# A change to a kernel

A Trainium2 kernel in raw Bass. Each change is traced through the code before it is run; then its result is given, and at the end why.

## The inputs

From the reference program:

~~~python
D_MODEL = 1024
BATCH = 1
SEQ = 256
DEPTH = 1
CTX_LEN = 256
GRID_W = 64
NORM_EPS = 1e-6
SGU_WIDTH = 1024
SGU_GROUPS = 8
SGU_GROUP_DIM = SGU_WIDTH // SGU_GROUPS
CHUNK = 128
TINY_DIM = 64
ATTN_BLOCK = 128
ROPE_BASE = 10000.0
NA_HEADS = 16
NA_HEAD_DIM = 32
NA_WIDTH = NA_HEADS * NA_HEAD_DIM
NA_ROWS = 8
NA_COLS = 16
N_EXPERTS = 64
TOP_K = 8
EXPERT_FF = 256
SHARED_FF = 256
ROUTE_SCALE = 2.5
EXPERT_BLOCK = 128
COL_U = 0
COL_V = COL_U + SGU_WIDTH
COL_TQ = COL_V + SGU_WIDTH
COL_TK = COL_TQ + TINY_DIM
COL_TV = COL_TK + TINY_DIM
COL_NQ = COL_TV + TINY_DIM
COL_NK = COL_NQ + NA_WIDTH
COL_NV = COL_NK + NA_WIDTH
COL_GA = COL_NV + NA_WIDTH
COL_GB = COL_GA + D_MODEL
IN_WIDTH = COL_GB + D_MODEL
DEPTH_2 = 2
HEAD_DIM = 64
SB_HEADS = 8
MOBA_HEADS = 8
SB_WIDTH = SB_HEADS * HEAD_DIM
MOBA_WIDTH = MOBA_HEADS * HEAD_DIM
SB_Q_BLOCK = 128
MOBA_BLOCK = 256
MOBA_TOPK = 3
MOBA_Q_CHUNK = 128
ROPE_THETA = 500000.0
ROPE_DIM = HEAD_DIM // 4
LN_EPS = 1e-5
def setup_inputs(seed=0):
    out = dict(first_inputs(seed))
    for name, value in second_inputs(seed + 1).items():
        if name != "x":
            out[name + "_2"] = value
    return out
def setup_inputs(seed=0):
    import zlib
    import numpy as np
    out = dict(_drawn_inputs(seed))
    spreads = {}
    factors = {'b_in': 4.1, 'sgu_ln_b': 8.0, 'na_rpb': 21.678}
    for name, (base, spread) in spreads.items():
        noise = np.random.default_rng([zlib.crc32(name.encode()), seed]).standard_normal(out[name].shape)
        drawn = base * np.exp(spread * noise) if base else spread * noise
        out[name] = __import__('jax').numpy.asarray(drawn.astype(out[name].dtype))
    for name, factor in factors.items():
        out[name] = (out[name] * factor).astype(out[name].dtype)
    return out
~~~

## The kernel

This version passes the check below. Parts that the changes do not touch are left out, as marked.

~~~python
from contextlib import ExitStack
import numpy as np
import concourse.bass as bass
from concourse import mybir
ALU = mybir.AluOpType
ACT = mybir.ActivationFunctionType
AX_X = mybir.AxisListType.X
F32 = mybir.dt.float32
F32R = mybir.dt.float32r
I32 = mybir.dt.int32
P = 128
D = 1024
S = 256
TT = S // P
KT = D // P
# ... lines 16 to 27 left out
FF = 256
# ... lines 29 to 42 left out
DFF = 2816
FT = DFF // P
ALPHA = (2 * L2) ** 0.25
CHUNK = 512
# ... lines 47 to 64 left out
        at, n = CONST[name]
# ... lines 66 to 96 left out
        self.at = 0
# ... lines 98 to 100 left out
        self.before = {}
        self.in_loop = None
        self.iterations = {}
    def take(self, key, slot=None):
        s = self.slots[self.at % len(self.slots)] if slot is None else slot
        assert key not in self.place, key
        self.place[key] = (s, self.count[s], 0)
        self.before[key] = [self.owner[s]] if self.owner[s] is not None else []
        self.owner[s] = key
        self.count[s] += 1
        self.at += slot is None
        if self.in_loop is not None:
            self.in_loop[1].append(key)
# ... lines 114 to 118 left out
        for key in keys:
# ... lines 120 to 123 left out
        for s, key in first.items():
# ... lines 125 to 131 left out
SCORE_BANKS, TURNED_BANKS, FILL_BANKS = (0, 1), (2, 6), (3, 4, 5)
NA_QUADS = TT * NH // 4
QUAD_BANKS, TURN_BANKS, FILL_BANK = (3, 4, 5, 6), (0, 1), 2
PASSES = ((0, 0), (0, 1), (1, 0))
def plan():
    main, long, hold = Ring([0, 1, 2]), Ring([3, 4, 5, 6]), Ring([7])
# ... lines 138 to 152 left out
    for g, (r, at) in enumerate(((main, 1), (long, 3), (long, 5), (main, 1))):
# ... lines 154 to 181 left out
    for s in range(NA_QUADS):
        for i in range(4):
            long.take(("ns", s, i), QUAD_BANKS[i])
            main.take(("npT", s, i), TURN_BANKS[i % 2])
        hold.take(("nO", s))
    for t in range(TT):
        hold.take(("nr", t))
        main.take(("nrm", t))
    for i, (name, n) in enumerate(GATES):
        chunk(("win", name, n), (name, n, 1), "w_in", (COL_GA, COL_GB)[i // 2] + n * CHUNK)
        for t in range(TT):
            long.take((name, n, t))
        if i:
            long.take(("row", 2 * i - 2))
            long.take(("row", 2 * i - 1))
    long.take(("row", 6))
    long.take(("row", 7))
    for t in range(TT):
        for n in range(2):
            main.take(("sg", t, n))
    for g in range(4):
        main.take(("oaT", g))
# ... lines 204 to 207 left out
    for t in range(TT):
        for n in range(2):
            long.take(("upa", n, t))
            long.take(("upb", n, t))
    for g in range(4):
        main.take(("mT", g))
    for n in range(2):
        chunk(("wo", n), ("wo", n, 1), "w_out", n * CHUNK)
    for t in range(TT):
        for n in range(2):
            long.take(("wo", n, t))
    for g in range(4):
        main.take(("h2T", g))
    for t in range(TT):
        main.take(("rt", t))
    for f in range(2):
        main.take(("shg", f))
    for t in range(TT):
        main.take(("rk", t))
    main.take(("cnt", 0))
    last_jobs = {s: freed_by[units.owner[s]] for s in units.slots}
    units.at += (2 - units.at) % SLOTS
    for r in (main, long, hold, units):
        r.loop()
    for g in range(4):
        main.take(("l_xT", g))
    for name, at in (("vs", 2), ("qs", 0), ("ks", 1)):
        chunk(("l_in", name), (name, 1), "w_in_2", at * W2)
        for p in range(2):
            long.take((name, p))
    filler = 0
    for p in range(2 * NS):
        for side in range(2):
            main.take(("sc", p, side), SCORE_BANKS[side])
        for i in FILLERS_OF_STEP[p]:
# ... lines 243 to 245 left out
            long.take((name, n, t), FILL_BANKS[filler % 3])
            filler += 1
            if i == FILLERS_OF_STEP[2][0]:
                for name in ("qmT", "kmT"):
                    for t in range(TT):
                        long.take((name, t), FILL_BANKS[filler % 3])
                        filler += 1
            if i == FILLERS_OF_STEP[NS + 1][0]:
                long.take(("sums", 0), FILL_BANKS[filler % 3])
                filler += 1
        if p == NS + 1:
            long.take(("spread", 0), FILL_BANKS[filler % 3])
            filler += 1
        for side in range(2):
            (main, long)[side].take(("wT", p, side), TURNED_BANKS[side])
    long.take(("sums", 1), FILL_BANKS[filler % 3])
    main.take(("spread", 1), TURNED_BANKS[0])
    for b in range(2):
        for t in range(TT):
            hold.take(("o", b, t))
    for name, source in (("bs", "w_branch_sb_2"), ("bm", "w_branch_moba_2")):
        for n in range(2):
            unit((name, n), (name, n, 1), "half", source, n * CHUNK)
    for name in ("bs", "bm"):
        for t in range(TT):
            for n in range(2):
                long.take((name, n, t))
    for g in range(4):
        main.take(("l_mT", g))
    for n in range(2):
        chunk(("l_wo", n), ("l_wo", n, 1), "w_out_2", n * CHUNK)
# ... lines 277 to 284 stand in the diff
    for u, key in enumerate(FFN_UNITS):
# ... lines 286 to 298 stand in the diff
    banks = {**main.place, **long.place, **hold.place}
    return banks, units, freed_by, sources, order, last_jobs
SHIFT_SCALE = (0, 2, 1, 3)
GATES = [(name, n) for name in ("ga", "gb") for n in range(2)]
ROW_OF_CHUNK = [0, 0, 3, 3, 2, 2, 1, 1]
FILL_NAMES = [("qm", 0), ("km", 0), ("vm", 0), ("gs", 0), ("gs", 1), ("gm", 0), ("gm", 1)]
FILLERS = [(name, n, t) for name, n in FILL_NAMES for t in range(TT)]
NEXT_CHUNK = {p: [("l_in", *name, half) for half in range(2)]
              for p, name in ((0, ("vm", 0)), (1, ("gs", 0)), (2, ("gs", 1)), (3, ("gm", 0)), (4, ("gm", 1)))}
NEXT_CHUNK[5] = [("bs", 0), ("bs", 1)]
FILLERS_OF_STEP = ((0, 1, 2), (3, 4, 5), (6, 7), (8, 9), (10, 11), (12, 13))
FFN_UNITS = [("fg", 0), ("fu", 0)]
for _pair in range(1, FT // 2):
    FFN_UNITS += [("fg", _pair), ("fu", _pair), ("fd", _pair - 1)]
FFN_UNITS.append(("fd", FT // 2 - 1))
# ... lines 314 to 320 left out
HIGH_PLACE += [(1, 2, 3, 0, 4, 5)[u % 6] for u in range(len(FFN_UNITS))]
SPLIT_UNITS += FFN_UNITS
# ... lines 323 to 325 left out
    if layer and key in FIRST_UNITS:
        return 4 + FIRST_UNITS.index(key)
    return HIGH_PLACE[SPLIT_UNITS.index(key)]
SPLIT_DURING = [FFN_UNITS[3 * p + 4:3 * p + 7] for p in range(FT // 2)]
LAYER_KEYS = ("l_in", "bs", "bm", "l_wo", "fg", "fu", "fd")
def build(nc, a):
    banks, units, freed_by, sources, order, last_jobs = plan()
    ctx = ExitStack()
    with ctx:
# ... lines 335 to 337 left out
        def sem(name):
            if name not in sems:
                sems[name] = ctx.enter_context(nc.semaphore(name))
            return sems[name]
        all_banks = ctx.enter_context(nc.psum_tensor("bank", [P, 8, CHUNK], F32))
# ... lines 343 to 357 left out
        with nc.sbuf_tensor("split", [P, 22528], F32R) as split, nc.sbuf_tensor("routed", [P, 5888], F32R) as routed:
# ... lines 359 to 370 left out
            def take(self, n):
                self.at += n
                assert self.at <= 320
                return cols[:, self.at - n:self.at]
        cc = Columns()
        c_col = cc.take(2 * KT)
        ada_b = cc.take(2 * KT)
        gain = cc.take(KT)
# ... lines 379 to 381 left out
        sc_col = cc.take(2 * KT)
        mod = cc.take(4 * KT)
        mixA = cc.take(2 * KT)
# ... lines 385 to 401 left out
        hT = area(6144, 2, KT, S)
# ... lines 403 to 454 left out
        silu = area(13312, 2, S)
        fh32 = area(12288, 4, S)
        xs = split[:, 0:2 * KT * S].rearrange("p (w k t) -> p w k t", w=2, k=KT)
# ... lines 458 to 462 left out
        fh = split[:, 10240:10240 + 8 * S].rearrange("p (f w t) -> p f w t", f=4, w=2)
# ... lines 464 to 474 left out
        def bank(key):
            return psum[banks[key][0]]
        def wait_bank(eng, key, it=0):
            b, n, per = banks[key]
            if n or per:
                eng.wait_ge(bank_free[b], n + it * per)
        def wait_full(eng, key, it=0):
            b, n, per = banks[key]
            eng.wait_ge(bank_full[b], n + 1 + it * per)
        def wait_out(eng, key, it=0):
            b, n, per = banks[key]
            eng.wait_ge(bank_free[b], n + 1 + it * per)
        def full(ins, key):
            ins.then_inc(bank_full[banks[key][0]], 1)
        def out(ins, key):
            ins.then_inc(bank_free[banks[key][0]], 1)
# ... lines 491 to 495 left out
        def wait_weights(eng, key, it=0):
# ... lines 497 to 501 left out
        def wait_split(eng, key, it):
            eng.wait_ge(sem("split_ready"), NU * it + SPLIT_UNITS.index(key) + 1)
# ... lines 504 to 508 left out
        def halves(key, cols_, it):
            return [v.rearrange("p (k n) -> p k n", n=cols_) for v in (upper(key, it), lower(key))]
        def wait_used(eng, key, it):
            job = freed_by[key]
            if job[0] == "down":
                eng.wait_ge(sem("down_done"), (FT // 2 - 1) * (it + 1) + job[1] + 1)
            else:
                wait_full(eng, job, it)
# ... lines 517 to 527 left out
        def overflow(eng, most, body, after=None):
# ... lines 529 to 536 left out
        def _(sp):
            def load(key, it=0):
                s = units.place[key][0]
                for before in units.before[key]:
                    back = before[0] == "previous iteration"
                    job = freed_by[before[1] if back else before]
                    if job[0] == "down":
                        sp.wait_ge(sem("down_done"), (FT // 2 - 1) * (it + (0 if back else 1)) + job[1] + 1)
                        sp.sem_inc(sem("slots_freed"), 1)
                        continue
                    if job[0] == "ada_summed":
                        sp.wait_ge(sem(job[0]), job[1])
# ... lines 549 to 652 left out
            for t in range(TT):
                sp.wait_ge(sem("x_new"), 2 * TT * L2 + t + 1)
# ... lines 655 to 706 left out
        def _(pe):
            mm = nc.tensor.matmul
            def turn(dst, src, m=P):
                return nc.tensor.transpose(dst, src, k("ident")[0:m, 0:m])
            def turns(key, pieces_, it=0):
                wait_bank(pe, key, it)
                for j, src in enumerate(pieces_):
                    last = turn(bank(key)[0:src.shape[1], j * P:(j + 1) * P], src)
                full(last, key)
            def turn_pair(key, src, g):
                turns(key, [src[:, t, (2 * g + j) * P:(2 * g + j + 1) * P] for j in range(2) for t in range(TT)])
            def turn_tile(name, src, t, it=0):
                count_ = src.shape[2] // CHUNK
                for half in range(count_):
                    turns(name + (count_ * t + half,), [src[:, t, (4 * half + j) * P:(4 * half + j + 1) * P] for j in range(4)], it)
            def wait_tile(name, t, halves=2, it=0):
                for half in range(halves):
                    wait_out(pe, name + (halves * t + half,), it)
            def token_major(key, left, t, units_, kts, it=0, cols_=CHUNK, done=True):
                wait_bank(pe, key, it)
                n = 0
                for uk in units_:
                    wait_weights(pe, uk, it)
                    wv = w(uk, kts, cols_)
# ... lines 731 to 748 left out
            pe.sem_inc(sem("down_done"), FT // 2 - 1)
# ... lines 750 to 968 left out
            def rows_in(i):
# ... lines 970 to 972 left out
                for j in range(2):
                    for s_ in range(2):
                        kt = 4 * half + 2 * j + s_
# ... lines 976 to 1059 left out
            def products(e, done):
                pe.wait_ge(sem("over_landed"), 48 * done + 48)
                pe.wait_ge(sem("over_vector"), 6 * done + 1)
                for f in range(2):
                    for j in range(2):
                        wv = over_unit(j).rearrange("p (k n) -> p k n", n=FF)
# ... lines 1066 to 1070 left out
                wv = over_unit(2).rearrange("p (k n) -> p k n", n=D)
# ... lines 1072 to 1079 left out
            def token_split(key, left, t, units_, kts, it, between=None):
                wait_bank(pe, key, it)
                n = 0
                for uk in units_:
# ... lines 1084 to 1086 left out
                    wv = halves(uk, CHUNK, it)
# ... lines 1088 to 1104 left out
            for layer in range(L2):
                def input_turn(t):
                    pe.wait_ge(sem("x_new"), t + 1 + 2 * TT * layer)
# ... lines 1108 to 1116 left out
                for name in ("qs", "ks"):
                    for p in range(2):
                        feature_split((name, p), xs, both(("l_in", name)), (2 * p, 2 * p + 1), layer)
# ... lines 1120 to 1122 left out
                def scores(p):
# ... lines 1124 to 1127 left out
                    for j, f in enumerate(fs):
                        for n, (a_, b_) in enumerate(PASSES):
                            for side in range(2):
                                r = slice(side * DH2, (side + 1) * DH2)
                                last = mm(bank(("sc", p, side))[:, j * keys:(j + 1) * keys], q2[r, a_, f, t * P:(t + 1) * P],
                                          k2[r, b_, f, 0:keys], start=(n == 0), stop=(n == 2))
                                if n == 2 and f == fs[-1]:
                                    full(last, ("sc", p, side))
                def weights_turn(p):
                    for side in range(2):
# ... lines 1138 to 1141 left out
                        turns(("wT", p, side), [rw[:, side, j * P:(j + 1) * P] for j in range(4)], layer)
                def weighted_sum(p):
# ... lines 1144 to 1149 left out
                    for j, f in enumerate(fs):
                        for kt in range(t + 1):
                            at = (j * (t + 1) + kt) * P
                            for side in range(2):
                                h = 2 * f + side
                                last = mm(bank(("o", b, t))[side * DH2:(side + 1) * DH2, f * P:(f + 1) * P],
                                          val[:, kt, h * DH2:(h + 1) * DH2], wT_[:, side, at:at + P],
                                          start=(kt == 0), stop=(kt == t))
                    if fs[-1] == 3:
                        last.then_inc(sem("values_summed"), 1)
                def sums_turn(t):
# ... lines 1161 to 1165 left out
                    full(last, ("sums", t))
                def sums_spread(t):
                    wait_out(pe, ("sums", t), layer)
                    wait_bank(pe, ("spread", t), layer)
                    full(mm(bank(("spread", t))[:, :], k("pair")[0:2, :], inverse[0:2, :], start=True, stop=True), ("spread", t))
                def filler(i):
                    name, n, t = FILLERS[i]
                    token_split((name, n, t), xs, t, both(("l_in", name, n)), 4, layer)
                for p in range(2 * NS):
# ... lines 1175 to 1183 left out
                    if p == NS - 1:
                        pe.wait_ge(sem("roped"), 2 * TT * (layer + 1))
                        for which, name in enumerate(("qmT", "kmT")):
                            for t in range(TT):
                                turns((name, t), [qk[:, which, t, j * P:(j + 1) * P] for j in range(4)], layer)
# ... lines 1189 to 1197 left out
                def merged_turn(t):
                    pe.wait_ge(sem("l_merged"), 2 * TT * layer + 2 * (t + 1))
                    turn_tile(("l_mT",), lmg, t, layer)
                for b, (name, left) in enumerate((("bs", oTs), ("bm", oTm))):
                    for t in range(TT):
                        if b == 0:
                            pe.wait_ge(sem("o_left"), TT * layer + t + 1)
                        else:
                            pe.wait_ge(sem("o_right"), TT * layer + t + 1)
                        for n in range(2):
                            token_split((name, n, t), left, t, [(name, n)], 4, layer)
                            if (b, t, n) == (0, 0, 0):
                                sums_spread(1)
# ... lines 1211 to 1228 stand in the diff
                        key = ("fd", n, t)
                        if d == 0:
                            wait_bank(pe, key, layer)
                        for f in range(2):
                            for i, (a_, b_) in enumerate(PASSES):
                                last = mm(bank(key)[:, :], fh[:, (2 * d + f) % 4, a_, t * P:(t + 1) * P],
                                          wv[b_][:, f, n * CHUNK:(n + 1) * CHUNK],
                                          start=(d == 0 and f == 0 and i == 0),
                                          stop=(d == FT // 2 - 1 and f == 1 and i == 2))
                        if d == FT // 2 - 1:
# ... lines 1239 to 1259 stand in the diff
                    down(FT // 2 - 2, t)
                    down(FT // 2 - 1, t)
        @block.scalar
        def _(act):
            A = nc.scalar.activation
            def turned(name, dst, halves=2, it=0, tiles=range(TT)):
                for t in tiles:
                    for half in range(halves):
                        key = name + (halves * t + half,)
                        wait_full(act, key, it)
                        out(A(dst[:, 4 * half:4 * half + 4, t * P:(t + 1) * P],
                              bank(key)[:, :].rearrange("p (a b) -> p a b", b=P), ACT.Copy), key)
            act.wait_ge(sem("cols_landed"), 16)
            act.wait_ge(sem("wide_clear"), 1)
            A(sc_wide[:, :, 0:2], c_col.rearrange("p (k w) -> p k w", w=2), ACT.Silu).then_inc(sem("silu_ready"), 1)
            A(sc_col, c_col, ACT.Silu).then_inc(sem("silu_ready"), 1)
            act.wait_ge(sem("norm_sums"), 1)
            A(small[:, 4:8], small[:, 0:4], ACT.Sqrt).then_inc(sem("norm_roots"), 1)
            for half in range(2):
                for n in SHIFT_SCALE[2 * half:2 * half + 2]:
                    wait_full(act, ("ar", n))
                    out(A(ada_rows[:, n, :], bank(("ar", n))[:, :], ACT.Copy), ("ar", n))
                act.wait_ge(sem("mix_scale"), half + 1)
                for g in (2 * half, 2 * half + 1):
                    wait_full(act, ("cT", g))
                    for j in range(2):
                        ft = 2 * g + j
                        last = A(hT[:, 1, ft, :], bank(("cT", g))[:, j * S:(j + 1) * S], ACT.Identity,
# ... lines 1288 to 1293 left out
            A(nqs[:, 0], nq32, ACT.Copy).then_inc(sem("nq_high"), 1)
            wait_full(act, ("tqT", 0))
            out(A(tT[0:TINY, 0:S], bank(("tqT", 0))[0:TINY, 0:S], ACT.Copy), ("tqT", 0))
            wait_full(act, ("tkT", 0))
            out(A(tT[0:TINY, S:S + CHUNK], bank(("tkT", 0))[0:TINY, :], ACT.Copy), ("tkT", 0))
# ... lines 1299 to 1302 left out
            for t in range(TT):
                wait_full(act, ("tpT", t))
                out(A(prT[:, t, :], bank(("tpT", t))[:, :], ACT.Copy), ("tpT", t))
                wait_full(act, ("tO", t))
                out(A(ttT[0:TINY, t * P:(t + 1) * P], bank(("tO", t))[0:TINY, 0:P], ACT.Copy), ("tO", t))
            for s in range(NA_QUADS + 1):
                if s:
                    for i in range(4):
                        wait_full(act, ("npT", s - 1, i))
                        out(A(na_prT[:, i, :], bank(("npT", s - 1, i))[:, :], ACT.Copy), ("npT", s - 1, i))
# ... lines 1313 to 1317 left out
                if s:
                    t, g = divmod(s - 1, 4)
                    wait_full(act, ("nO", s - 1))
                    out(A(obT[:, g, t * P:(t + 1) * P], bank(("nO", s - 1))[:, 0:P], ACT.Copy), ("nO", s - 1))
            for t in range(TT):
                wait_full(act, ("nr", t))
                out(A(na_r[0:4, t, :], bank(("nr", t))[0:4, :], ACT.Copy), ("nr", t))
            for which, (buf, name) in enumerate(((v_, "v"), (u_, "u"))):
# ... lines 1326 to 1342 left out
            for t in range(TT):
                A(h2s[:, 0, t], h2k[:, t], ACT.Copy).then_inc(sem("h2_high"), 1)
# ... lines 1345 to 1347 left out
            def silus(job, it=0):
                for f in range(2):
                    wait_full(act, (job, f), it)
                    A(act_ff[:, f, :], bank((job, f))[:, 0:S], ACT.Silu).then_inc(sem("silu_done"), 1)
# ... lines 1352 to 1362 left out
            for p in range(PAIRS + 1):
# ... lines 1364 to 1366 left out
                A(sil[:, p % 2, :], hidden_bank[:, 0:FF], ACT.Silu).then_inc(sem("sil_done"), 1)
# ... lines 1368 to 1370 left out
                A(hidT[:, p % 2, :], turn_bank[:, S:2 * S], ACT.Copy).then_inc(sem("hidT_done"), 1)
                for n in range(2):
                    act.wait_ge(sem("down_full"), 2 * p + n + 1)
                    A(ys[:, 0, n * CHUNK:(n + 1) * CHUNK], down_banks[n][:, :], ACT.Copy).then_inc(sem("high_done"), 1)
# ... lines 1375 to 1380 left out
            def high(layer, *key):
                u = SPLIT_UNITS.index(key)
                wait_weights(act, key, layer)
                earlier = [(l, v) for l in range(layer + 1) for v in range(NU) if (l, v) < (layer, u)]
                for l, v in reversed(earlier):
                    if high_place(SPLIT_UNITS[v], l) == high_place(key, layer):
                        wait_used(act, SPLIT_UNITS[v], l)
                        break
                A(upper(key, layer), ring[:, units.place[key][0], :], ACT.Copy).then_inc(sem("high_ready"), 1)
            for key in FIRST_UNITS:
                high(0, *key)
            def silus_over(e, done):
                for f in range(2):
                    act.wait_ge(sem("over_tensor"), 6 * done + 2 + f)
                    A(act_ff[:, f, :], psum[f][:, 0:S], ACT.Silu).then_inc(sem("over_scalar"), 1)
            overflow(act, most, silus_over)
            def turned_high(layer, name, halves_=range(4)):
                for g in halves_:
                    wait_full(act, (name, g), layer)
                    A(xs[:, 0, 4 * (g % 2):4 * (g % 2) + 4, g // 2 * P:(g // 2 + 1) * P],
                      bank((name, g))[:, :].rearrange("p (a b) -> p a b", b=P), ACT.Copy).then_inc(sem("turned_high"), 1)
# ... lines 1402 to 1405 left out
            for layer in range(L2):
# ... lines 1407 to 1409 left out
                for name, dst, scale in (("qs", q2, DH2 ** -0.5), ("ks", k2, 1.0)):
                    for p in range(2):
                        wait_full(act, (name, p), layer)
                        A(dst[:, 0, 2 * p:2 * p + 2, :].rearrange("p a b -> p (a b)"), bank((name, p))[:, :], ACT.Copy,
                          scale=scale).then_inc(sem("heads_high"), 1)
                    for half in range(2):
                        high(layer, "l_in", {"qs": "qm", "ks": "km"}[name], 0, half)
                def gate_out(i):
                    name, n, t = FILLERS[i]
                    if name in ("gs", "gm"):
                        wait_full(act, (name, n, t), layer)
                        out(A(gates[("gs", "gm").index(name)][:, t, n * CHUNK:(n + 1) * CHUNK], bank((name, n, t))[:, :],
                              ACT.Copy), (name, n, t))
                def sums_out(t):
                    wait_full(act, ("sums", t), layer)
                    out(A(inverse[0:2, :], bank(("sums", t))[0:2, :], ACT.Copy), ("sums", t))
                def weights_out(p):
                    for side in range(2):
                        wait_full(act, ("wT", p, side), layer)
                        out(A(wT_[:, side, :], bank(("wT", p, side))[:, :], ACT.Copy), ("wT", p, side))
                def values_out(p):
                    b, t = p // NS, STEPS[p % NS][0]
                    if p % NS in LAST_OF_TILE:
                        act.wait_ge(sem("values_summed"), 2 * TT * layer + TT * b + t + 1)
                        values = bank(("o", b, t))[:, :].rearrange("p (f q) -> p f q", q=P)
                        if b == 0:
                            if t == 0:
                                wait_used(act, ("l_in", "km", 0, 0), layer)
                            A(oTs[:, 0, :, t * P:(t + 1) * P], values, ACT.Copy).then_inc(sem("o_left_high"), 1)
                        else:
                            if t:
                                act.wait_ge(sem("o_right"), TT * layer + t)
                            out(A(o32, values, ACT.Copy), ("o", b, t))
                def values_high(t):
                    act.wait_ge(sem("o_scaled"), TT * layer + t + 1)
                    A(oTm[:, 0, :, t * P:(t + 1) * P], o32, ACT.Copy).then_inc(sem("o_right_high"), 1)
                for p in range(2 * NS):
# ... lines 1447 to 1459 left out
                    else:
                        for side in range(2):
                            act.wait_ge(sem("mb_max"), 2 * NS * layer + 2 * (p - NS) + side + 1)
                            for j, f in enumerate(fs):
# ... lines 1464 to 1470 left out
                    if p == NS - 1:
                        for name, dst in (("qmT", q2), ("kmT", k2)):
                            for t in range(TT):
                                wait_full(act, (name, t), layer)
                                A(dst[:, 0, :, t * P:(t + 1) * P], bank((name, t))[:, :].rearrange("p (f q) -> p f q", q=P),
                                  ACT.Copy).then_inc(sem("heads_high"), 1)
# ... lines 1477 to 1484 left out
                    if p in NEXT_CHUNK:
                        for half in range(2):
                            high(layer, *NEXT_CHUNK[p][half])
# ... lines 1488 to 1491 left out
                values_out(2 * NS - 1)
                high(layer, "bm", 0)
                high(layer, "bm", 1)
                wait_out(act, FILLERS[-1], layer)
                for t in range(TT):
                    for b in range(2):
                        A(gates[b][:, t, :], gates[b][:, t, :], ACT.Sigmoid).then_inc(sem("gates_ready"), 1)
                values_high(1)
                high(layer, "l_wo", 0, 0)
                high(layer, "l_wo", 0, 1)
                turned_high(layer, "l_mT", (0, 1))
# ... lines 1503 to 1522 stand in the diff
                        high(layer, *key)
                    if layer < L2 - 1 and pair >= FT // 2 - 2:
                        high(layer + 1, *FIRST_UNITS[pair - FT // 2 + 2])
                for t in range(TT):
                    act.wait_ge(sem("l_var"), 2 * TT * layer + TT + t + 1)
                    A(lnv[:, 2 + t:3 + t], lnv[:, t:t + 1], ACT.Sqrt).then_inc(sem("l_root"), 1)
                    if layer < L2 - 1:
                        turned_high(layer + 1, "l_xT", (2 * t, 2 * t + 1))
        @block.vector
        def _(dve):
            V = nc.vector
# ... lines 1534 to 1563 left out
            for half in range(2):
                key = ("mod", half)
                fs = slice(4 * half, 4 * half + 4)
                wait_full(dve, key)
                for i in range(2):
                    at = KT * i + 4 * half
# ... lines 1570 to 1576 left out
                step(V.tensor_scalar(a3[:, fs, :], m3[:, KT + 4 * half:KT + 4 * half + 4, :], 1.0, None, ALU.add))
# ... lines 1578 to 1581 left out
                for g in (2 * half, 2 * half + 1):
                    wait_full(dve, ("xT", g))
                    for j in range(2):
                        ft = 2 * g + j
                        last = V.tensor_scalar(hT[:, 0, ft, :], bank(("xT", g))[:, j * S:(j + 1) * S],
# ... lines 1587 to 1634 left out
            V.tensor_tensor(nqs[:, 1], nq32, nqs[:, 0], ALU.subtract).then_inc(sem("nq_low"), 1)
# ... lines 1636 to 1647 left out
            def ada_product(n, into, kt):
                if kt % 4 == 0:
                    wait_weights(dve, ("ada", n, kt // 4))
                wv = w(("ada", n, kt // 4), 4, CHUNK)[:, kt % 4, :]
# ... lines 1652 to 1775 left out
            for t in range(TT):
                dve.wait_ge(sem("h2_high"), t + 1)
                V.tensor_tensor(h2s[:, 1, t], h2k[:, t], h2s[:, 0, t], ALU.subtract).then_inc(sem("h2_low"), 1)
# ... lines 1779 to 1887 left out
            for p in range(PAIRS + 1):
# ... lines 1889 to 1892 left out
                V.scalar_tensor_tensor(out=hid[:, p % 2, :], in0=hidden_bank[:, FF:2 * FF], scalar=slot_w[:, p % 3:p % 3 + 1],
# ... lines 1894 to 1905 left out
                for n in range(2):
                    dve.wait_ge(sem("high_done"), 2 * p + n + 1)
                    V.tensor_tensor(ys[:, 1, n * CHUNK:(n + 1) * CHUNK], down_banks[n][:, :], ys[:, 0, n * CHUNK:(n + 1) * CHUNK],
                                    ALU.subtract).then_inc(sem("low_ready"), 1)
            def low(layer, *key):
                dve.wait_ge(sem("high_ready"), NU * layer + SPLIT_UNITS.index(key) + 1)
                V.tensor_tensor(lower(key), ring[:, units.place[key][0], :], upper(key, layer), ALU.subtract)\
                    .then_inc(sem("split_ready"), 1)
            def turned_low(layer, name, which, halves_=range(4)):
                for g in halves_:
                    dve.wait_ge(sem("turned_high"), 12 * layer + 4 * which + g + 1)
                    at = (slice(None), slice(4 * (g % 2), 4 * (g % 2) + 4), slice(g // 2 * P, (g // 2 + 1) * P))
                    out(V.tensor_tensor(xs[:, 1][at], bank((name, g))[:, :].rearrange("p (a b) -> p a b", b=P),
                                        xs[:, 0][at], ALU.subtract), (name, g))
            low(0, *FIRST_UNITS[0])
            dve.wait_ge(sem("combined"), PAIRS + 1)
            for t in range(TT):
                for n in range(2):
                    c = slice(n * CHUNK, (n + 1) * CHUNK)
# ... lines 1925 to 1927 left out
            def sums(e, done):
# ... lines 1929 to 1932 left out
                for n in range(2):
                    for t in range(TT):
                        c = slice(n * CHUNK, (n + 1) * CHUNK)
# ... lines 1936 to 1949 left out
            def final_norm(t):
# ... lines 1951 to 1953 left out
                V.scalar_tensor_tensor(out=x[:, t, :], in0=x[:, t, :], scalar=small[:, 34 + t:35 + t],
                                       in1=fin_g, op0=ALU.mult, op1=ALU.mult).then_inc(sem("x_new"), 1)
# ... lines 1956 to 1960 left out
            low(0, *FIRST_UNITS[1])
            turned_low(0, "l_xT", 0, (0, 1))
            settle()
            squares(1)
            final_norm(1)
            turned_low(0, "l_xT", 0, (2, 3))
            dve.wait_ge(sem("x_new"), TT)
            for layer in range(L2):
                def layer_norm(jobs, g, b, which):
                    for t in range(TT):
                        for n in range(2):
                            c = slice(n * CHUNK, (n + 1) * CHUNK)
                            wait_full(dve, (jobs, n, t), layer)
                            out(V.scalar_tensor_tensor(out=x[:, t, c], in0=x[:, t, c], scalar=ALPHA,
# ... lines 1975 to 1980 stand in the diff
                        settle()
                        V.tensor_scalar(lnv[:, t:t + 1], lnm[:, 2 * t + 1:2 * t + 2], LN_EPS, None, ALU.add)\
                            .then_inc(sem("l_var"), 1)
                        if which and t and layer < L2 - 1:
                            turned_low(layer + 1, "l_xT", 0, (0, 1))
                        step(V.scalar_tensor_tensor(out=x[:, t, :], in0=x[:, t, :], scalar=lnm[:, 2 * t:2 * t + 1],
                                                    in1=g, op0=ALU.subtract, op1=ALU.mult))
                        dve.wait_ge(sem("l_root"), 2 * TT * layer + TT * which + t + 1)
                        step(V.reciprocal(lnv[:, 2 + t:3 + t], lnv[:, 2 + t:3 + t]))
                        settle()
                        V.scalar_tensor_tensor(out=x[:, t, :], in0=x[:, t, :], scalar=lnv[:, 2 + t:3 + t],
                                               in1=b, op0=ALU.mult, op1=ALU.add).then_inc(sem("x_new"), 1)
                    dve.wait_ge(sem("x_new"), 2 * TT * layer + TT * (which + 2))
                for half in range(2):
                    low(layer, "l_in", "qs", half)
# ... lines 1996 to 1998 left out
                for half in range(2):
                    low(layer, "l_in", "ks", half)
                for i, (name, dst, scale) in enumerate((("qs", q2, DH2 ** -0.5), ("ks", k2, 1.0))):
                    for p in range(2):
                        dve.wait_ge(sem("heads_high"), 8 * layer + 2 * i + p + 1)
                        cut = (slice(None), slice(2 * p, 2 * p + 2))
                        out(V.scalar_tensor_tensor(out=dst[:, 1][cut].rearrange("p a b -> p (a b)"), in0=bank((name, p))[:, :],
                                                   scalar=scale, in1=dst[:, 0][cut].rearrange("p a b -> p (a b)"),
                                                   op0=ALU.mult, op1=ALU.subtract), (name, p))
                    for half in range(2):
                        low(layer, "l_in", ("qm", "km")[i], 0, half)
                def rotate(which, t):
                    v3 = qk[:, which, t, :].rearrange("p (h d) -> p h d", d=DH2)
# ... lines 2012 to 2016 left out
                    for j, (src, name) in enumerate(((x1, "pcos"), (x2, "psin"), (x2, "pcos"), (x1, "psin"))):
                        step(V.tensor_tensor(tmp[j], src, table(name), ALU.mult))
                    settle()
                    step(V.tensor_tensor(x1, tmp[0], tmp[1], ALU.subtract))
                    V.tensor_tensor(x2, tmp[2], tmp[3], ALU.add).then_inc(sem("roped"), 1)
                def filler_out(i):
                    name, n, t = FILLERS[i]
                    key = (name, n, t)
                    if name in ("qm", "km", "vm"):
# ... lines 2026 to 2028 left out
                        else:
                            which = ("qm", "km").index(name)
                            out(V.tensor_scalar(qk[:, which, t, :], bank(key)[:, :], (DH2 ** -0.5, 1.0)[which], None,
                                                ALU.mult), key)
                            wait_out(dve, key, layer)
                            rotate(which, t)
                def heads_of(ap, nh):
                    return ap.rearrange("p (h k) -> p h k", h=nh)
                def stick_b(p, side):
# ... lines 2038 to 2049 left out
                    for j in range(nh):
                        back = slice((j + 1) * keys - 1, j * keys - 1 if j else None, -1)
                        step(V.tensor_tensor_scan(r_[:, back], e_[:, back], k("zeros")[:, 0:keys], 0.0, ALU.add, ALU.add))
                    settle()
                    out(V.tensor_tensor(r_, z, r_, ALU.subtract), ("sc", p, side))
# ... lines 2055 to 2082 left out
                def values_low(b, t):
                    cut = (slice(None), slice(None), slice(t * P, (t + 1) * P))
                    if b == 0:
                        dve.wait_ge(sem("o_left_high"), TT * layer + t + 1)
                        out(V.tensor_tensor(oTs[:, 1][cut], bank(("o", 0, t))[:, :].rearrange("p (f q) -> p f q", q=P),
                                            oTs[:, 0][cut], ALU.subtract), ("o", 0, t))
                        wait_out(dve, ("o", 0, t), layer)
                        dve.sem_inc(sem("o_left"), 1)
                    else:
                        dve.wait_ge(sem("o_right_high"), TT * layer + t + 1)
                        V.tensor_tensor(oTm[:, 1][cut], o32, oTm[:, 0][cut], ALU.subtract).then_inc(sem("o_right"), 1)
                def heads_low():
                    for i, (name, dst) in enumerate((("qmT", q2), ("kmT", k2))):
                        for t in range(TT):
                            dve.wait_ge(sem("heads_high"), 8 * layer + 4 + 2 * i + t + 1)
                            out(V.tensor_tensor(dst[:, 1, :, t * P:(t + 1) * P],
                                                bank((name, t))[:, :].rearrange("p (f q) -> p f q", q=P),
                                                dst[:, 0, :, t * P:(t + 1) * P], ALU.subtract), (name, t))
                for p in range(2 * NS):
# ... lines 2102 to 2120 left out
                    if p in NEXT_CHUNK:
                        for half in range(2):
                            low(layer, *NEXT_CHUNK[p][half])
# ... lines 2124 to 2133 left out
                def merged(n, t):
                    c = slice(n * CHUNK, (n + 1) * CHUNK)
# ... lines 2136 to 2140 left out
                low(layer, "bm", 0)
                normalise(1)
                low(layer, "bm", 1)
# ... lines 2144 to 2146 left out
                values_low(1, 1)
                low(layer, "l_wo", 0, 0)
                merged(0, 0)
                low(layer, "l_wo", 0, 1)
                merged(1, 0)
                merged(0, 1)
                turned_low(layer, "l_mT", 1, (0, 1))
                merged(1, 1)
                low(layer, "l_wo", 1, 0)
                low(layer, "l_wo", 1, 1)
                turned_low(layer, "l_mT", 1, (2, 3))
                dve.wait_ge(sem("ln_landed"), 64 * (layer + 1))
# ... lines 2159 to 2175 stand in the diff
                        low(layer, *key)
                    if layer < L2 - 1 and pair >= FT // 2 - 2:
                        low(layer + 1, *FIRST_UNITS[pair - FT // 2 + 2])
                layer_norm("fd", ln[:, 2, :], ln[:, 3, :], 1)
                if layer < L2 - 1:
                    turned_low(layer + 1, "l_xT", 0, (2, 3))
def kernel(**inputs):
    import concourse.bacc as bacc
    from concourse.bass_utils import run_bass_kernel_spmd
    def arr(name):
        return np.asarray(inputs[name])
# ... lines 2187 to 2189 left out
    data = {
        "x": arr("x")[0], "ctx": arr("ctx")[0],
        "cols": np.concatenate([c.reshape(KT, P, 2).transpose(1, 0, 2).reshape(P, 2 * KT),
# ... lines 2193 to 2219 left out
~~~

## The check

Each version is built for the chip and then run in the instruction-level simulator with its race detector on. The run must end, and the outputs must be finite and agree with the reference within bounds. A version can fail by a data race, a semaphore race, a deadlock, NaN or inf, wrong values, a read of memory that it has not written, or a refusal by the build. The simulator fills memory that was never written with NaN and refuses most reads of bytes that still belong to an earlier tile.

## Change 1, to the kernel above

~~~diff
--- before.py
+++ after.py
@@ -277,8 +277,6 @@
     for t in range(TT):
         for n in range(2):
             long.take(("l_wo", n, t))
-    for g in range(4):
-        main.take(("l_yT", g))
     for t in range(TT):
         for n in range(2):
             long.take(("fd", n, t))
@@ -286,13 +284,23 @@
         name, pair = key
         kind, source = {"fg": ("ff", "w_ffn_gate_2"), "fu": ("ff", "w_ffn_up_2"), "fd": ("down", "w_ffn_down_2")}[name]
         if name != "fd":
-            job = ("fg", 2 * pair + 1)
+            job = ("fg", 2 + pair if pair < 2 else 2 * pair + 1)
         elif pair < FT // 2 - 1:
             job = ("down", pair)
         else:
             job = ("fd", 1, 1)
         unit(key, job, kind, source, pair * FF)
-    for f in range(FT):
+    main.take(("l_yT", 0))
+    main.take(("l_yT", 1))
+    main.take(("fg", 0))
+    main.take(("l_yT", 2))
+    main.take(("l_yT", 3))
+    hold.take(("fg", 1))
+    main.take(("fg", 2))
+    main.take(("hT", 0))
+    main.take(("fg", 3))
+    main.take(("hT", 1))
+    for f in range(4, FT):
         main.take(("fg", f))
     for r in (main, long, hold, units):
         r.end_loop(L2)
@@ -1211,18 +1219,21 @@
                             if (b, t, n) == (1, 1, 0):
                                 merged_turn(0)
                 merged_turn(1)
+                def normed_turn(t):
+                    pe.wait_ge(sem("x_new"), TT + t + 1 + 2 * TT * layer)
+                    turn_tile(("l_yT",), x, t, layer)
                 for t in range(TT):
                     wait_tile(("l_mT",), t, 2, layer)
                     for n in range(2):
                         token_split(("l_wo", n, t), lms, t, both(("l_wo", n)), 4, layer)
-                for t in range(TT):
-                    pe.wait_ge(sem("x_new"), TT + t + 1 + 2 * TT * layer)
-                    turn_tile(("l_yT",), x, t, layer)
-                for g in range(4):
-                    wait_out(pe, ("l_yT", g), layer)
+                        if (t, n) == (1, 0):
+                            normed_turn(0)
                 def down(d, t):
                     if t == 0:
-                        pe.wait_ge(sem("hidden_split"), FT * layer + 2 * (d + 1))
+                        if d < 2:
+                            wait_out(pe, ("hT", d), layer)
+                        else:
+                            pe.wait_ge(sem("hidden_split"), (FT - 4) * layer + 2 * (d - 1))
                         wait_split(pe, ("fd", d), layer)
                     wv = halves(("fd", d), D, layer)
                     for n in range(2):
@@ -1239,21 +1250,48 @@
                             full(last, key)
                     if t == TT - 1 and d < FT // 2 - 1:
                         last.then_inc(sem("down_done"), 1)
-                for pair in range(FT // 2):
-                    if pair < FT // 2:
-                        for f in range(2):
-                            key = ("fg", 2 * pair + f)
-                            wait_bank(pe, key, layer)
-                            for j, name in enumerate(("fg", "fu")):
-                                if f == 0:
-                                    wait_split(pe, (name, pair), layer)
-                                wv = halves((name, pair), FF, layer)
-                                for kt in range(KT):
-                                    for i, (a_, b_) in enumerate(PASSES):
-                                        last = mm(bank(key)[:, j * S:(j + 1) * S], wv[a_][:, kt, f * P:(f + 1) * P],
-                                                  xs[:, b_, kt, :], start=(kt == 0 and i == 0), stop=(kt == KT - 1 and i == 2))
-                            full(last, key)
-                    if 0 < pair < FT // 2 - 1:
+                def hidden_rows(pair, t, between=None):
+                    key = ("fg", 2 * t + pair)
+                    wait_bank(pe, key, layer)
+                    for j, name in enumerate(("fg", "fu")):
+                        if j and between:
+                            between()
+                        if t == 0:
+                            wait_split(pe, (name, pair), layer)
+                        wv = halves((name, pair), FF, layer)
+                        for kt in range(KT):
+                            for i, (a_, b_) in enumerate(PASSES):
+                                last = mm(bank(key)[:, j * S:(j + 1) * S], xs[:, a_, kt, t * P:(t + 1) * P], wv[b_][:, kt, :],
+                                          start=(kt == 0 and i == 0), stop=(kt == KT - 1 and i == 2))
+                    full(last, key)
+                def hidden_turn(pair):
+                    for t in range(TT):
+                        wait_out(pe, ("fg", 2 * t + pair), layer)
+                    turns(("hT", pair), [fh32[:, 2 * t + pair, f * P:(f + 1) * P] for f in range(2) for t in range(TT)], layer)
+                wait_tile(("l_yT",), 0, 2, layer)
+                hidden_rows(0, 0)
+                normed_turn(1)
+                hidden_rows(1, 0)
+                wait_tile(("l_yT",), 1, 2, layer)
+                hidden_rows(0, 1)
+                hidden_rows(1, 1, lambda: hidden_turn(0))
+                down(0, 0)
+                hidden_turn(1)
+                down(0, 1)
+                for pair in range(2, FT // 2):
+                    for f in range(2):
+                        key = ("fg", 2 * pair + f)
+                        wait_bank(pe, key, layer)
+                        for j, name in enumerate(("fg", "fu")):
+                            if f == 0:
+                                wait_split(pe, (name, pair), layer)
+                            wv = halves((name, pair), FF, layer)
+                            for kt in range(KT):
+                                for i, (a_, b_) in enumerate(PASSES):
+                                    last = mm(bank(key)[:, j * S:(j + 1) * S], wv[a_][:, kt, f * P:(f + 1) * P],
+                                              xs[:, b_, kt, :], start=(kt == 0 and i == 0), stop=(kt == KT - 1 and i == 2))
+                        full(last, key)
+                    if pair < FT // 2 - 1:
                         for t in range(TT):
                             down(pair - 1, t)
                 for t in range(TT):
@@ -1503,20 +1541,41 @@
                 high(layer, "l_wo", 1, 0)
                 high(layer, "l_wo", 1, 1)
                 turned_high(layer, "l_mT", (2, 3))
+                for key in FFN_UNITS[0:2]:
+                    high(layer, *key)
                 for t in range(TT):
-                    for key in FFN_UNITS[2 * t:2 * t + 2]:
-                        high(layer, *key)
                     act.wait_ge(sem("l_var"), 2 * TT * layer + t + 1)
                     A(lnv[:, 2 + t:3 + t], lnv[:, t:t + 1], ACT.Sqrt).then_inc(sem("l_root"), 1)
-                turned_high(layer, "l_yT")
-                for pair in range(FT // 2):
+                    turned_high(layer, "l_yT", (2 * t, 2 * t + 1))
+                    if t == 0:
+                        for key in FFN_UNITS[2:4]:
+                            high(layer, *key)
+                def hidden_silu(f):
+                    wait_full(act, ("fg", f), layer)
+                    if f >= 2:
+                        wait_out(act, ("fg", f - 2), layer)
+                    A(silu[:, f % 2, :], bank(("fg", f))[:, 0:S], ACT.Silu).then_inc(sem("l_silu"), 1)
+                def rows_high(pair):
+                    wait_full(act, ("hT", pair), layer)
+                    A(fh[:, 2 * pair:2 * pair + 2, 0, :], bank(("hT", pair))[:, :].rearrange("p (f s) -> p f s", s=S),
+                      ACT.Copy).then_inc(sem("rows_high"), 1)
+                high(layer, "fd", 0)
+                hidden_silu(0)
+                hidden_silu(1)
+                high(layer, "fg", 2)
+                hidden_silu(2)
+                high(layer, "fu", 2)
+                rows_high(0)
+                hidden_silu(3)
+                high(layer, "fd", 1)
+                rows_high(1)
+                high(layer, "fg", 3)
+                high(layer, "fu", 3)
+                for pair in range(2, FT // 2):
                     for key in SPLIT_DURING[pair][:-2]:
                         high(layer, *key)
                     for f in (2 * pair, 2 * pair + 1):
-                        wait_full(act, ("fg", f), layer)
-                        if f >= 2:
-                            wait_out(act, ("fg", f - 2), layer)
-                        A(silu[:, f % 2, :], bank(("fg", f))[:, 0:S], ACT.Silu).then_inc(sem("l_silu"), 1)
+                        hidden_silu(f)
                         wait_out(act, ("fg", f), layer)
                         A(fh[:, f % 4, 0, :], fh32[:, f % 4, :], ACT.Copy).then_inc(sem("hidden_high"), 1)
                     for key in SPLIT_DURING[pair][-2:]:
@@ -1975,6 +2034,9 @@
                                                        in1=bank((jobs, n, t))[:, :], op0=ALU.mult, op1=ALU.add), (jobs, n, t))
                             wait_out(dve, (jobs, n, t), layer)
                             step(V.bn_stats(small[:, 40 + 6 * n:46 + 6 * n], x[:, t, c]))
+                            if (which, t, n) == (0, 1, 0):
+                                turned_low(layer, "l_yT", 2, (0, 1))
+                                low(layer, *FFN_UNITS[2])
                         settle()
                         dve.sem_inc(sem("stats_read"), 1)
                         step(V.bn_aggr(lnm[:, 2 * t:2 * t + 2], small[:, 40:52]))
@@ -2159,17 +2221,35 @@
                 for key in FFN_UNITS[:2]:
                     low(layer, *key)
                 layer_norm("l_wo", ln[:, 0, :], ln[:, 1, :], 0)
-                turned_low(layer, "l_yT", 2)
-                for key in FFN_UNITS[2:4]:
-                    low(layer, *key)
-                for pair in range(FT // 2):
+                low(layer, *FFN_UNITS[3])
+                turned_low(layer, "l_yT", 2, (2, 3))
+                def hidden_out(f):
+                    dve.wait_ge(sem("l_silu"), FT * layer + f + 1)
+                    out(V.tensor_tensor(fh32[:, f % 4, :], silu[:, f % 2, :], bank(("fg", f))[:, S:2 * S], ALU.mult),
+                        ("fg", f))
+                def rows_low(pair):
+                    dve.wait_ge(sem("rows_high"), 2 * layer + pair + 1)
+                    at = (slice(None), slice(2 * pair, 2 * pair + 2))
+                    out(V.tensor_tensor(fh[:, :, 1][at], bank(("hT", pair))[:, :].rearrange("p (f s) -> p f s", s=S),
+                                        fh[:, :, 0][at], ALU.subtract), ("hT", pair))
+                hidden_out(0)
+                low(layer, "fd", 0)
+                hidden_out(1)
+                low(layer, "fg", 2)
+                hidden_out(2)
+                rows_low(0)
+                low(layer, "fu", 2)
+                hidden_out(3)
+                low(layer, "fd", 1)
+                rows_low(1)
+                low(layer, "fg", 3)
+                low(layer, "fu", 3)
+                for pair in range(2, FT // 2):
                     for key in SPLIT_DURING[pair][:-2]:
                         low(layer, *key)
                     for f in (2 * pair, 2 * pair + 1):
-                        dve.wait_ge(sem("l_silu"), FT * layer + f + 1)
-                        out(V.tensor_tensor(fh32[:, f % 4, :], silu[:, f % 2, :], bank(("fg", f))[:, S:2 * S], ALU.mult),
-                            ("fg", f))
-                        dve.wait_ge(sem("hidden_high"), FT * layer + f + 1)
+                        hidden_out(f)
+                        dve.wait_ge(sem("hidden_high"), (FT - 4) * layer + f - 3)
                         V.tensor_tensor(fh[:, f % 4, 1, :], fh32[:, f % 4, :], fh[:, f % 4, 0, :], ALU.subtract)\
                             .then_inc(sem("hidden_split"), 1)
                     for key in SPLIT_DURING[pair][-2:]:
~~~

### Trace

1. The hunks, in order.
- Plan, takes: `l_yT` leaves its old place. The new main order is y0, y1, fg0, y2, y3, fg2, hT0, fg3, hT1, fg4 onward. `("fg", 1)` goes to `hold`, a ring of bank 7 alone.
- Plan, jobs: pairs 0 and 1 are freed by fg2 and fg3.
- PE: `normed_turn(0)` moves between the `l_wo` splits. `hidden_rows` and `hidden_turn` replace the first two pairs, and `down` waits on `hT` for d < 2.
- ACT: `l_yT` is evacuated by halves. `hidden_silu` and `rows_high` are added, with new semaphore `rows_high`.
- DVE, layer norm: `turned_low` and one `low` enter at (which, t, n) = (0, 1, 0).
- DVE, feed-forward: `hidden_out` and `rows_low` are added. `hidden_split` and `hidden_high` now count FT - 4 per layer.

2. Does the main ring fill in its take order? Call the slots a, b, c from y0 on.
- a gets y0, y2, hT0, fg4. b gets y1, y3, fg3. c gets fg0, fg2, hT1.
- PE issues y0, y1, fg0, y2, y3, fg1, fg2, then fg3's first half, hT0, fg3's second half, `down(0, 0)`, hT1.
- Each slot's fills follow its takes. hT0 waits for y2's release, fg3 for y3's, hT1 for fg2's. Order within each main bank closes.

3. Is the arithmetic of the first pairs right? `xs[:, a_, kt, t * P:(t + 1) * P]` is stationary (128 by 128) and `wv[b_][:, kt, :]` moves 256 columns, so the bank receives 128 tokens by 256 features at `j * S`.
- Gate occupies columns 0 to 255 and up 256 to 511, as `hidden_silu` and `hidden_out` read them.
- The second `start` clears the bank's bits but not its data (the Trainium skill's PSUM page), and the gate group is complete by then.
- `hidden_turn` lays pieces out at j = 2f + t, which matches "(f s)" with s = 256. Shapes agree.

4. Is fh32 reused too early? Slots 0 to 3 hold index 2t + pair. hT0 reads 0 and 2, hT1 reads 1 and 3. `hidden_out(4)` writes slot 0 only after `l_silu` for fg4, whose matmuls PE issues after both turns. Matmuls complete in program order, so this closes.

5. Does the early `l_yT` half overwrite operands of `l_wo`? `turned_high(layer, "l_yT", (0, 1))` writes xs columns 0 to 127. The `l_wo` tiles for t = 0 precede `normed_turn(0)` on PE; the remaining one is t = 1, n = 1. If `lms` aliases xs (its line is left out), that tile reads tokens 128 to 255. No overlap follows from the token ranges.

6. Can the layer norm lock? DVE at t = 1, n = 0 waits y0 and y1 through `turned_high`. ACT gets there after root 0. PE runs `normed_turn(0)` after `l_wo` (0, 1), needing `x_new` for t = 0, which DVE posted in its t = 0 trip. PE does not need DVE's t = 1 trip for that. No cycle.

7. Are split units produced in order? ACT: fg0, fu0, fg1, fu1, fd0, fg2, fu2, fd1, fg3, fu3; `SPLIT_DURING[2]` then starts at unit 10, fd2. DVE has the same order. High place 1 of fu2 (u = 6) needs fg0 used, freed by fg2, and `hidden_silu(2)` comes first. Closed.

8. The new counts: pairs 2 to 10 give 18 increments, which is FT - 4 = 18. `down(2, 0)` waits 18·layer + 2, met by f = 4 and 5. `hidden_high` for f = 4 waits 18·layer + 1. `rows_high` gives 2 per layer. All agree.

9. Now bank 7. In the loop the hold ring takes `("o", 0, 0)`, `("o", 0, 1)`, `("o", 1, 0)`, `("o", 1, 1)`, then `("fg", 1)`. `take` stores `self.count[s]` and adds one each time, so if o(0,0) has count n, fg1 has count n + 4.

10. Release side: does `wait_bank(pe, ("fg", 1))` pass? It needs bank_free[7] at n + 4 in layer 0. The four o tiles each call `out`: `values_low` for b = 0, and `out(A(o32, values, ACT.Copy), ("o", b, t))` for b = 1. Four releases arrive, so PE may write fg1.

11. Full side: `wait_full` is `eng.wait_ge(bank_full[b], n + 1 + it * per)`, so for fg1 in layer 0 it asks for n + 5. Who increments bank_full[7] for the o tiles?
- `weighted_sum` ends with `if fs[-1] == 3:` and `last.then_inc(sem("values_summed"), 1)`, with no `full(last, ("o", b, t))`.
- The next printed line is `def sums_turn(t):`, so nothing follows in that function.
- The consumer agrees: `act.wait_ge(sem("values_summed"), 2 * TT * layer + TT * b + t + 1)` is used in place of `wait_full`. DVE's o reads follow `o_left_high` and `o_scaled` style semaphores.
The four o tiles thus count in `take` and in bank_free but not in bank_full.

12. Did any wait depend on bank_full[7] in the loop before the change? The printed in-loop hold takes were only the four o tiles, none read through `wait_full`. The missing increments were harmless there. The new fg1 is the first in-loop key on bank 7 to use `full` and `wait_full`.

13. Values in layer 0: even with every earlier hold key calling `full` once, as the printed consumers of `nO` and `nr` expect, bank_full[7] is n at loop entry. PE's `full(last, ("fg", 1))` makes it n + 1. ACT in `hidden_silu(1)` waits for n + 5. Could a later increment lift it? The next fg1 is in layer 1, after PE finishes layer 0.

14. What PE does meanwhile: it reaches `hidden_rows(1, 1, ...)`, whose `hidden_turn(0)` waits release of fg2. That release needs DVE's `hidden_out(2)`, preceded by `hidden_out(1)`, which waits `l_silu` 2. ACT is stuck before that increment. PE, ACT and DVE all stop, so no further increment of bank_full[7] can come.

15. Left-out lines around `weighted_sum` (1144 to 1149, 1175 to 1183) and the body of `end_loop` are unseen. The separate semaphore `values_summed` attached to the final matmul gives no sign of a second increment there. `end_loop` supplies the per-trip term, which is multiplied by it = 0 in layer 0.

16. Ranking: main banks, shapes, split order and the new totals close. The fault is the wait for fg1 on bank 7, four increments too high because o tiles signal `values_summed` instead of bank_full. It is met on the first layer on every schedule, before any output. The forecast is a hang with ACT waiting at `hidden_silu(1)`.

Verdict before the run: it deadlocks (chance of passing: 8 in 100).

### Result

The version deadlocked.

~~~text
DeadlockException: Deadlock detected!
simulate(): machine quiescent with 18 timeline(s) still parked — deadlock:
  core 0 I-10931: parked on SemWait { wait: SyncWait { sync_type: semaphore, id: 107, ant_name: Some("bank_full7"), wait_mode: sem_ge_imm, wait_value: Some(19), wait_reg: None }, receive_overhead_ns: 8 }
  core 0 I-13284: parked on SemWait { wait: SyncWait { sync_type: semaphore, id: 231, ant_name: Some("l_silu"), wait_mode: sem_ge_imm, wait_value: Some(2), wait_reg: None }, receive_overhead_ns: 7 }
  core 0 I-566: parked on SemWait { wait: SyncWait { sync_type: semaphore, id: 100, ant_name: Some("bank_full0"), wait_mode: sem_ge_imm, wait_value: Some(41), wait_reg: None }, receive_overhead_ns: 0 }
[cut]
~~~

## Trying a fix

Steps 11 and 13 found this fault. `bank_full7` parked at 19 is their n + 5 with n = 14, while `l_silu` at 2 is the wait of step 14. A repair must supply one increment per `o` tile; adding it beside `values_summed` leaves that semaphore's other users alone.

~~~diff
--- before.py
+++ after.py
@@ -1166,4 +1166,5 @@
                     if fs[-1] == 3:
                         last.then_inc(sem("values_summed"), 1)
+                        pe.sem_inc(bank_full[banks[("o", b, t)][0]], 1)
                 def sums_turn(t):
                     pe.wait_ge(sem("mb_inverse"), TT * layer + t + 1)
~~~

Four increments for the `o` tiles lift `bank_full7` to 18 and the last matmul of `("fg", 1)` makes it 19; five per layer then match the takes. A sequencer increment with no wait or drain before it for the tile's matmuls, as here, does not prove them complete, but no printed wait rests on it alone: the `fg` wait also needs its own matmul. Later increments follow the release of `("fg", 1)`. The remaining risk is a race or another fault in the reordered feed-forward part, hidden until now; the printed orders close. Chance of passing: 77 in 100.

The patched version passed the check.

The run confirms that one increment per `o` tile cures the hang, and no second fault showed; the patched version was not run on a chip. The change is kept whole, and no order between engines is added. "That semaphore's other users" rests on left-out lines: the one printed wait on `values_summed` is ACT's in `values_out`. The increment could instead sit on the matmul through `full`, with that wait and any other on `values_summed` turned into `wait_full`. The "must" of the try is too strict: a separate semaphore for `("fg", 1)`, raised by its last matmul and waited on in `hidden_silu(1)`, could also end the hang. Neither form was run.

## Why change 1 failed

`take` adds one to `self.count[s]` for every key, and `wait_full` numbers its wait by that count, so a `wait_full` assumes one `full` for every earlier key on the bank of the key it waits for. Before the change no printed in-loop key on bank 7 used `wait_full`, so the missing increments did no harm. A chip would hang too: the Trainium skill's page on debugging hangs lists unsatisfiable semaphore waits as a cause (not run).

The trace in hindsight. The forecast was right, and by the real cause; steps 11 and 13 decided it.

Step 11 is loose in one clause: "DVE's o reads follow `o_left_high` and `o_scaled` style semaphores". The printed wait on `o_scaled` is ACT's, in `values_high`. DVE's `values_low` waits on `o_left_high` and `o_right_high`. Nothing rests on that clause.

Step 13 assumed that earlier hold keys each call `full`, partly from left-out lines. The message fixes only the number of takes, but the pass bears the assumption out: the patch adds just four increments, and the wait was met.

Step 5 left the place of `lms` open. The passing run reached those lines and reported no race there.

To carry over. When a key moves to another bank in a scheme that numbers waits by takes, check that every earlier key on that bank raises both the full and the free semaphore; a tile signalled only through a separate semaphore, instead of the bank's full one, leaves the full count short.
